# A change to a kernel

A Trainium2 kernel in raw Bass. Each change is traced through the code before it is run; then its result is given, and at the end why.

## The inputs

From the reference program:

~~~python
D_MODEL = 1024
BATCH = 1
SEQ = 512
DEPTH = 1
DEC_BATCH = 8
DEC_SEQ = 4
PAST_LEN = 1024
PAGE_SIZE = 128
HEAD_DIM = 64
NSA_WIDTH = 3 * D_MODEL // 4
NSA_HEADS = NSA_WIDTH // HEAD_DIM
NSA_GROUPS = 2
NSA_HPG = NSA_HEADS // NSA_GROUPS
CMP_LEN = 32
CMP_STRIDE = 16
CMP_HID = 64
SLC_BLOCK = 64
N_SELECT = 16
WINDOW = 512
Q_BLOCK = 64
FORCE_SCORE = 1e4
RWKV_WIDTH = 3 * D_MODEL // 4
RWKV_HEAD_DIM = 64
RWKV_HEADS = RWKV_WIDTH // RWKV_HEAD_DIM
DECAY_LORA = 64
ICL_LORA = 64
GATE_LORA = 128
RWKV_SPLITS = (RWKV_WIDTH, RWKV_WIDTH, RWKV_WIDTH, DECAY_LORA, ICL_LORA, GATE_LORA)
RWKV_PROJ = 3 * RWKV_WIDTH + DECAY_LORA + ICL_LORA + GATE_LORA
GN_EPS = 64e-5
MEM_TOKENS = 256
MEM_HEADS = 4
MEM_WIDTH = D_MODEL // 2
MEM_HEAD_DIM = MEM_WIDTH // MEM_HEADS
N_BRANCHES = 3
D_FF = ((-(-8 * D_MODEL // 3) + 255) // 256) * 256
NSA_KV_COLS = 3 * 2 * NSA_GROUPS * HEAD_DIM
RMS_EPS = 1e-6
kernel_name = 'nsa_rwkv7_memory_hybrid_step'
~~~

The reference program's inputs, by name, type and shape:

~~~text
x_prompt: float32 [1, 512, 1024]
x_sample: float32 [8, 4, 1024]
cache_cmp_k: float32 [1, 80, 128, 2, 64]
cache_cmp_v: float32 [1, 80, 128, 2, 64]
cache_slc_k: float32 [1, 80, 128, 2, 64]
cache_slc_v: float32 [1, 80, 128, 2, 64]
cache_win_k: float32 [1, 8, 512, 2, 64]
cache_win_v: float32 [1, 8, 512, 2, 64]
state_rwkv_shift: float32 [1, 8, 2560]
state_rwkv_wkv: float32 [1, 8, 12, 64, 64]
cache_mem_k: float32 [1, 8, 256, 4, 128]
cache_mem_v: float32 [1, 8, 256, 4, 128]
page_table: int32 [8, 8]
mem_prompt: float32 [1, 256, 1024]
attn_norm: float32 [1, 1024]
w_in: float32 [1, 1024, 7716]
cmp_pe_k: float32 [1, 32, 64]
cmp_w1_k: float32 [1, 2048, 64]
cmp_b1_k: float32 [1, 64]
cmp_w2_k: float32 [1, 64, 64]
cmp_pe_v: float32 [1, 32, 64]
cmp_w1_v: float32 [1, 2048, 64]
cmp_b1_v: float32 [1, 64]
cmp_w2_v: float32 [1, 64, 64]
rwkv_mu: float32 [1, 2560]
rwkv_w0: float32 [1, 768]
rwkv_w2: float32 [1, 64, 768]
rwkv_a0: float32 [1, 768]
rwkv_a2: float32 [1, 64, 768]
rwkv_g2: float32 [1, 128, 768]
rwkv_kk: float32 [1, 768]
rwkv_ka: float32 [1, 768]
rwkv_rk: float32 [1, 12, 64]
rwkv_ln_g: float32 [1, 768]
rwkv_ln_b: float32 [1, 768]
mem_norm: float32 [1, 1024]
w_mem_kv: float32 [1, 1024, 1024]
w_o_nsa: float32 [1, 768, 1024]
w_o_rwkv: float32 [1, 768, 1024]
w_o_mem: float32 [1, 512, 1024]
w_out: float32 [1, 1024, 1024]
ffn_norm: float32 [1, 1024]
w_gate: float32 [1, 1024, 2816]
w_up: float32 [1, 1024, 2816]
w_down: float32 [1, 2816, 1024]
final_norm: float32 [1024]
~~~

## The kernel

This version passes the check below. Parts that the changes do not touch are left out, as marked.

~~~python
import numpy as np
from contextlib import ExitStack
import concourse.bass as bass
from concourse import mybir
F32 = mybir.dt.float32
I32 = mybir.dt.int32
BF16 = mybir.dt.bfloat16
ALU = mybir.AluOpType
ACT = mybir.ActivationFunctionType
AX = mybir.AxisListType.X
P = 128
D = 1024
KT = D // P
TP, TS = 512, 32
T = TP + TS
HALF_T = T // 2
QT = TP // P
HD = 64
NG, HPG = 2, 6
NB, NQ = 8, 4
# ... lines 21 to 25 left out
CMP = 16
NC_P = TP // CMP - 1
NC_S = PAST // CMP - 1
PAIRS = 6
C = 64
NCH = TP // C
# ... lines 32 to 37 left out
T_Q, T_KV, T_MQ, N_IN = 0, 6, 12, 16
R_R, R_K, R_V, R_LORA, R_GD, N_RW = 0, 6, 12, 18, 19, 20
# ... lines 40 to 51 left out
SEG = {}
# ... lines 53 to 63 left out
def constants():
    c = np.zeros((P, N_CONST), np.float32)
    def put(name, a):
        lo, hi = SEG[name]
        a = np.asarray(a, np.float32)
        a = a.reshape(a.shape[0], -1)
        assert a.shape[1] == hi - lo, (name, a.shape)
        c[:a.shape[0], lo:hi] = a
    p = np.arange(P)[:, None]
    put("ident", np.eye(P))
    put("causal", np.where(np.arange(P)[None] <= p, 0, NEG))
    ends = np.arange(NC_P) * CMP + 2 * CMP - 1
    seen = ends[None, None] <= (np.arange(QT)[None, :, None] * P + p[:, :, None])
    put("cmpmask", np.where(seen, 0, NEG))
    put("cmp01", seen)
    row_b, row_q, row_real = p // 32, p % 4, (p % 32) < HPG * NQ
    tok = np.arange(TS)[None]
    new = [(tok // NQ == row_b + 4 * half) & (tok % NQ <= row_q) for half in range(2)]
    put("newmask", np.concatenate([np.where(m, 0, NEG) for m in new], 1))
    put("winfirst", np.where(np.arange(NQ)[None] >= row_q, 0, NEG))
    put("winnew", np.concatenate([np.where(m, 0, NEG) for m in new], 1))
    put("headsum", (p // HD) == (np.arange(P)[None] // HD))
    same = (row_b == row_b.T) & (row_q == row_q.T) & row_real & row_real.T
    put("samequery", same)
    put("blockno", np.tile(np.arange(1, 15), (P, 1)))
    def gram(n, allowed):
        s, t = np.arange(n)[:, None], np.arange(n)[None]
        strict, incl = allowed(s, t) & (s < t), allowed(s, t) & (s <= t)
        return np.block([[incl, strict], [incl, strict]])
    def tri(n, allowed, levels):
        t, s = np.arange(n)[:, None], np.arange(n)[None]
# ... lines 95 to 100 left out
    every = lambda s, t: (s >= 0) & (t >= 0)
    mine = lambda s, t: s // NQ == t // NQ
    put("gram_p", gram(C, every))
    put("tri_p", tri(C, every, (2, 4, 8, 16, 32)))
    put("x2t_p", np.tile(tri(C, every, (1,))[:C].T, (2, 1)))
# ... lines 106 to 112 stand in the diff
def tiles(w):
    k, m = w.shape
    return w.reshape(k // P, P, m // P, P).transpose(2, 1, 0, 3).reshape(m // P, P, k)
def layout(i):
    f = lambda n: np.asarray(i[n])
# ... lines 118 to 129 left out
    merge = np.concatenate([tiles(w_nsa), tiles(f("w_o_rwkv")[0]), tiles(f("w_o_mem")[0])], axis=2)
# ... lines 131 to 139 left out
    chunks = lambda n: f(n)[0].reshape(N_PHYS, PAGE // CMP, CMP, P).transpose(0, 3, 2, 1).reshape(N_PHYS, P, PAGE)
# ... lines 141 to 143 left out
    w1 = np.stack([f(f"cmp_w1_{n}")[0].reshape(2, CMP, HD, HD).transpose(2, 1, 0, 3) for n in "kv"], 1)
# ... lines 145 to 198 left out
def bc(ap, axis, n):
    a = ap.unsqueeze(axis)
    shape = list(a.shape)
    shape[axis] = n
    return a.to_broadcast(shape)
# ... lines 204 to 210 left out
def program(nc, A):
    with ExitStack() as ctx:
# ... lines 213 to 216 left out
        acc = [ctx.enter_context(nc.psum_tensor(f"acc{n}", [P, 2, 512], F32)) for n in range(4)]
# ... lines 218 to 229 left out
        def region(start, *shape):
            if start is None:
                start = at[0]
            n = int(np.prod(shape))
            at[0] = start + n
            assert at[0] <= 35200, at[0]
            ap = work[:, KT * T + start:KT * T + start + n]
            names = "abcd"[:len(shape)]
            if len(shape) == 1:
                return ap
            return ap.rearrange(f"p ({' '.join(names)}) -> p {' '.join(names)}",
                                **dict(zip(names[1:], shape[1:])))
        def const(name, rows=P):
            lo, hi = SEG[name]
            return cst[0:rows, lo:hi]
        def v(name, k, n=1):
            return vec[:, VEC[name] + k:VEC[name] + k + n]
        ident = const("ident")
# ... lines 248 to 272 left out
        pe_cols = region(None, 2, 16)
        b1 = region(None, 1)
        w2 = region(None, HD)
        att1 = at[0]
        w1_rows = region(att1, 2, 16, HD)
# ... lines 278 to 283 left out
        pre_bias = small[:, 94:95]
# ... lines 285 to 324 left out
        R_BT = at[0]
# ... lines 326 to 331 left out
        shift9 = region(None, 20, NB)
        shift_now = region(None, 20, 1 + NB)
# ... lines 334 to 343 left out
        pend = const("pend").rearrange("p (a c) -> p a c", a=PAIRS)
# ... lines 345 to 347 left out
        xT = region(R_BT, KT, T)
# ... lines 349 to 357 left out
        rz = region(0, 2, N_RW * T)
        def r_z(feats, i, t0, n):
            return rz[feats, :, i * T + t0:i * T + t0 + n]
# ... lines 361 to 363 left out
        XX = region(None, 2, 2, PAIRS * C).rearrange("p q x (i c) -> p q x i c", c=C)
        X = lambda par, i: XX[:, par, 0, i, :]
        XT = lambda par, i: XX[:, par, 1, i, :]
        Y = region(None, PAIRS, C)
        w_tm = region(None, PAIRS, C)
# ... lines 369 to 379 stand in the diff
        ones = region(None, P)
        assert at[0] <= att0
        yT = region(smp0, PAIRS, T)
        G = 3 * T
        assert at[0] + 2 * G <= smp1
# ... lines 385 to 405 left out
        staged, tb_mm, tv_mm, bk_rows, v_rows, gram_mm, gram_out, xt_made, x_mm, x_out, y_mm, y_out = map(
            sem, ("staged", "tb_mm", "tv_mm", "bk_rows", "v_rows", "gram_mm", "gram_out", "xt_made", "x_mm", "x_out",
# ... lines 408 to 410 left out
        fill_mm, fill_out = sem("fill_mm"), sem("fill_out")
        ws_mm, ws_out, uvb_done, uvb_used, wkv_done = map(
            sem, ("ws_mm", "ws_out", "uvb_done", "uvb_used", "wkv_done"))
# ... lines 414 to 434 left out
        cp_mm, cp_done = sem("cp_mm"), sem("cp_done")
# ... lines 436 to 445 left out
        N_FILL = N_IN + 3 * KT
        PLAN, PLANNED = {}, [0]
        def plan(key, steps):
            PLAN[key] = (PLANNED[0], PLANNED[0] + steps)
            PLANNED[0] += steps
        def filled(key):
            assert PLAN[key][1] % (2 * KT) == 0
            return PLAN[key][1] // (2 * KT)
        plan(("lo", -1), 4)
        for i in range(PAIRS):
            plan(("lo", i), 6 if i else 2)
            plan(("kn", i), 6)
        for i in range(PAIRS):
            plan(("ex", i), 28 if i else 34)
        plan(("ex", PAIRS), 10)
        assert PLANNED[0] == 2 * KT * N_IN
# ... lines 462 to 476 stand in the diff
        def leveled(c):
            return 5 * c
        qm_out = nc.dram_tensor("query_features", (P, 10, T), F32, kind="Internal").ap()
        rwkv_out = nc.dram_tensor("rwkv_rows", (P, PAIRS, T), F32, kind="Internal").ap()
        gate_rows = nc.dram_tensor("gate_rows", (36, TS), F32, kind="Internal").ap()
        gates_out = nc.dram_tensor("branch_gates", (KT, P, 3, T), F32, kind="Internal").ap()
# ... lines 483 to 487 left out
        NPC = PAGE // CMP
# ... lines 489 to 491 left out
        def _(sp):
# ... lines 493 to 522 left out
                for n in range(NPG):
                    sp.dma_start(k_pages[K_BUF[p]][:, b, n].rearrange("p k c -> p (k c)"),
                                 A["pages"][bass.ds(ids[n], 1), :, 0:3, :].rearrange("a p k c -> p (a k c)"))\
                      .then_inc(k_in[K_BUF[p]], 16)
            def window_keys(p):
# ... lines 528 to 534 stand in the diff
                    page_keys(0, 0, pages_of(0, 0))
                    page_keys(0, 1, pages_of(0, 1))
                    window_keys(0)
                n = f - N_IN
                to = (qm_out[:, f] if f < T_KV else A["kvT"][f - T_KV] if f < T_MQ else
# ... lines 540 to 542 left out
                sp.wait_ge(fill_out, 2 * f + 2)
                sp.dma_start(to, fill_now[:, f % 2, :]).then_inc(spilled[f % 2], 16)
            for n in range(2):
                sp.wait_ge(spilled[n], 16 * N_FILL // 2)
# ... lines 547 to 594 left out
        def _(pool):
# ... lines 596 to 606 left out
            store(pool.dma_start(A["win_kT_out"][:, :, 0:WIN - NQ], A["win_kT"][:, :, NQ:WIN]))
            store(pool.dma_start(A["win_v_out"][:, 0:WIN - NQ, :], A["win_v"][:, NQ:WIN, :]))
# ... lines 609 to 612 left out
            even, odd = slice(0, HD), slice(HD, P)
# ... lines 614 to 632 left out
            pool.wait_ge(tv_mm, NCH)
            own(pool.memset(v_now[even, :, 0:TS], 0.0))
            own(pool.memset(v_now[odd, :, TS:2 * TS], 0.0))
            stage(NCH, TP, TS)
            pool.wait_ge(staged, NCH + 1)
# ... lines 638 to 644 stand in the diff
            pool.dma_start(qT, qm_out[:, 0:6]).then_inc(in_back, 16)
            pool.wait_ge(o_mm, NCH + 1)
            for g in range(2):
                pool.dma_start(w1[g * HD:(g + 1) * HD].rearrange("p a c h -> p a (c h)"), A["cmp_w1"]).then_inc(cmp_in, 16)
            pool.dma_start(pe_cols, A["cmp_pe"]).then_inc(cmp_in, 16)
            pool.dma_start(b1, A["cmp_b1"]).then_inc(cmp_in, 16)
            pool.dma_start(w2, A["cmp_w2"]).then_inc(cmp_in, 16)
            pool.wait_ge(gates_stored, 16)
            for g in range(NG):
                pool.dma_start(grep[g * HD:(g + 1) * HD].rearrange("p n t -> p (n t)"),
                               bc(gate_rows[g * 18:(g + 1) * 18].rearrange("n t -> (n t)"), 0, HD)).then_inc(cmp_in, 16)
            for i in range(PAIRS):
                pool.wait_ge(wkv_sum, i + 1)
                pool.tensor_tensor(S_out[:, i], S_out[:, i], bc(pend[:, i, NCH:], 2, C), ALU.mult).then_inc(wkv_done, 1)
            pool.wait_ge(wkv_done, PAIRS)
            pool.dma_start(w1_rows, A["cmp_w1_rows"]).then_inc(cmp_in, 16)
# ... lines 661 to 671 left out
            pool.tensor_copy(q_rows[:, :, 0:HPG * NQ].rearrange("p b (r q) -> p b r q", q=NQ),
                             qT[:, :, TP:T].rearrange("p r (b q) -> p b r q", q=NQ))
            pool.tensor_copy(new_k, in_all[:, T_SK:T_WK + 1:T_WK - T_SK, TP:T])
            pool.tensor_copy(new_mq, mqT[:, :, TP:T]).then_inc(sq_done, 1)
            pool.wait_ge(sq_done, 1)
            pool.dma_start(A["win_kT_out"][:, :, WIN - NQ:WIN].rearrange("b p q -> p b q"),
                           new_k[:, 1, :].rearrange("p (b q) -> p b q", q=NQ)).then_inc(wkv_stored, 16)
            for b in range(NB):
                pool.dma_start(A["win_v_out"][b, WIN - NQ:WIN, :], v_tm[b * NQ:(b + 1) * NQ, 1, QT, :])\
                    .then_inc(wkv_stored, 16)
            pool.wait_ge(wkv_stored, 16 * (NB + 3))
# ... lines 683 to 704 left out
            for n in range(2):
                pool.wait_ge(spilled[n], 16 * N_FILL // 2)
# ... lines 707 to 722 left out
        def _(pe):
# ... lines 724 to 728 left out
            def settle():
                pe.sem_inc(pe_passed, 1)
# ... lines 731 to 782 left out
            def fill(key):
                for at_ in range(*PLAN.get(key, (0, 0))):
                    f, step = divmod(at_, 2 * KT)
                    half, k = divmod(step, KT)
                    if step == 0:
                        fill_w[0] = weights(S_IN + f)
                    if k == 0 and f:
                        pe.wait_ge(fill_out, 2 * f + half - 1)
                    mm = pe.matmul(acc[3][:, half, 0:HALF_T], fill_w[0][:, k, :], hT[:, k, half * HALF_T:(half + 1) * HALF_T],
                                   start=k == 0, stop=k == KT - 1)
                    if step == KT - 1:
                        mm.then_inc(fill_mm, 1)
                    elif step == 2 * KT - 1:
                        mm.then_inc(slot_used, 1)
# ... lines 797 to 800 left out
            for i in range(PAIRS):
# ... lines 802 to 812 left out
                tokens(2, const("headsum"), k_sq[:, i % 2, :]).then_inc(kn_mm, 1)
                fill(("kn", i))
            for i in range(PAIRS):
# ... lines 816 to 821 left out
                tokens(2, const("headsum"), rk_r[:, i % 2, :]).then_inc(bo_mm, 1)
            fill(("ex", PAIRS))
            both = lambda n: acc[n][:].rearrange("p a c -> p (a c)")
            feats = (slice(0, HD), slice(HD, P))
            def heads(n):
                return slice(0, n), slice(n, 2 * n)
            def crossed():
                for e in range(2):
                    for k in range(3):
                        yield e, 0, k, k
                        yield 1 - e, 1, k, 3 + k
            def turn_bk(c, n):
                pe.wait_ge(staged, c + 1)
                if c:
                    pe.wait_ge(x_out, solved(c))
# ... lines 837 to 856 left out
            def solve_first(c, n):
                rows, par = heads(n), c % 2
# ... lines 859 to 867 left out
            def solve_y(c, n, l):
                rows, par = heads(n), c % 2
                pe.wait_ge(x_out, solved(c) + l + 1)
# ... lines 871 to 875 left out
            def solve_x(c, n, l, last):
                rows, par = heads(n), c % 2
# ... lines 878 to 888 left out
            def from_uv(c, n):
                rows, par = heads(n), c % 2
# ... lines 891 to 908 left out
            def out_u(c, n):
                rows, par = heads(n), c % 2
                pe.wait_ge(w_out, c + 1)
                pe.wait_ge(x_out, solved(min(c, NCH)) + (6 if c < NCH else 2))
# ... lines 913 to 917 left out
            def out_y(c, n):
                par = c % 2
                for e, s, k, i in crossed():
                    mm = pe.matmul(acc[2][feats[e], s, k * C:k * C + n], uv[0:2 * n, par, i, e, :],
                                   gram[0:2 * n, par, e, i, 0:n], start=False, stop=True, skip_group_check=True)
                mm.then_inc(o_mm, 1)
            def out_s(c):
# ... lines 925 to 927 left out
                settle()
                for e, s, k, i in crossed():
                    mm = pe.matmul(acc[1][feats[e], s, k * C:(k + 1) * C], bk_tm[:, par, i, e * HD:(e + 1) * HD],
# ... lines 931 to 934 left out
            for c in range(NCH + 1):
                n, t0, levels = (C, c * C, 5) if c < NCH else (TS, TP, 1)
                turn_bk(c, n)
                fill((c, 0))
# ... lines 939 to 941 left out
                fill((c, 1))
                grams(c, n, t0, 1)
                fill((c, 2))
# ... lines 945 to 947 left out
                fill((c, 3))
                solve_first(c, n)
                fill((c, 4))
                for l in range(levels):
# ... lines 952 to 954 left out
                    fill((c, 5 + 2 * l))
                    solve_x(c, n, l, l == levels - 1)
                    fill((c, 6 + 2 * l))
            par, rows = NCH % 2, heads(TS)
# ... lines 959 to 980 stand in the diff
            out_u(NCH, TS)
            fill((NCH, 9))
            pe.wait_ge(u_out, NCH + 1)
            pe.wait_ge(u_out_odd, NCH + 1)
            settle()
            out_y(NCH, TS)
            fill((NCH, 10))
            pe.wait_ge(yt_out, NCH + 1)
            tokens(0, const("headsum"), zT[:, 0, :]).then_inc(gn_mean, 1)
            def new_states(i):
# ... lines 991 to 993 left out
                settle()
                for e in range(2):
                    mm = pe.matmul(acc[1][feats[e], i % 2, :], bk_tm[0:2 * TS, par, i, e * HD:(e + 1) * HD],
# ... lines 997 to 1000 left out
            for i in range(PAIRS):
                if i < PAIRS - 1:
                    pe.wait_ge(gn_diff, i + 1)
                    tokens(0, const("headsum"), zT[:, i + 1, :]).then_inc(gn_mean, 1)
# ... lines 1005 to 1007 left out
                tokens(2, const("headsum"), gn_sqr[:, i % 2, :]).then_inc(gn_var, 1)
                if i + 2 < PAIRS:
                    new_states(i + 2)
                fill(("gn", i))
            pe.wait_ge(wkv_sum, PAIRS)
            for i in range(PAIRS):
# ... lines 1014 to 1016 left out
                fill(("gf", i))
            pe.wait_ge(gn_done, PAIRS)
            pe.wait_ge(in_back, 48)
            for n, tile in enumerate((T_SV, T_WV)):
                for t in range(QT + 1):
                    rows = P if t < QT else TS
                    mm = pe.transpose(acc[n][0:rows, t // QT, t % QT * P:t % QT * P + P],
# ... lines 1024 to 1036 stand in the diff
                                       w1[g * HD:(g + 1) * HD, kind, c, h * HD:(h + 1) * HD],
# ... lines 1038 to 1043 stand in the diff
                mm = pe.matmul(acc[2][g * HD:(g + 1) * HD, 0, 64:64 + NC_P], w2[0:HD, :], hid[0:HD, g, 0:NC_P],
                               start=True, stop=True)
            for e in range(2):
                for g in range(NG):
                    rows = slice(e * HD + g * 32, e * HD + g * 32 + NC_P)
                    mm = pe.matmul(acc[2][rows, 1, 64 + g * HD:64 + (g + 1) * HD], hid[HD:P, g, 0:NC_P], w2[HD:P, :],
                                   start=True, stop=True)
            mm.then_inc(cp_mm, 1)
            pe.wait_ge(in_back, 64)
            for h in range(MEM_H):
                for n in range(2):
# ... lines 1055 to 1060 stand in the diff
                if t:
                    pe.wait_ge(cs_shift, t)
                settle()
                o = acc[0][:, :, 0:HPG * NC_P].rearrange("p g (r n) -> p g r n", r=HPG)
                for g in range(NG):
                    pe.matmul(o[:, g], bf_ident, bc(bf_cmp[:, t * NC_P:(t + 1) * NC_P], 1, HPG), start=True, stop=False)
                for r in range(HPG):
                    for g in range(NG):
                        gs = slice(g * HD, (g + 1) * HD)
# ... lines 1070 to 1072 left out
                fill(("cmp", t, 0))
                pe.wait_ge(cs_prob, t + 1)
                for j in range(HPG // 2):
                    mm = pe.transpose(acc[2][:, t % 2, j * P:(j + 1) * P],
                                      c_prob[:, 2 * j:2 * j + 2].rearrange("p r g n -> p (r g n)"), ident)
                mm.then_inc(cs_turn, 1)
                fill(("cmp", t, 1))
# ... lines 1080 to 1082 left out
                settle()
                for e in range(2):
                    rows = slice(e * HD, (e + 1) * HD)
                    mm = pe.matmul(acc[1][:, e, 0:3 * P], vc[rows, :], c_probT[rows].rearrange("p j t -> p (j t)"),
                                   start=True, stop=True)
                mm.then_inc(cs_out, 1)
            def compress(p):
# ... lines 1090 to 1092 left out
                settle()
                for h in range(2):
                    for c in range(CMP):
                        for g, kind in QUARTERS:
                            mm = pe.matmul(acc[2][kind * HD:(kind + 1) * HD, g, A_CONV + 1 - h:A_CONV + 1 - h + P],
                                           w1[g * HD:(g + 1) * HD, kind, c, h * HD:(h + 1) * HD],
                                           k_pages[K_BUF[p]][g * HD:(g + 1) * HD, :, :, kind, c * NPC:(c + 1) * NPC],
                                           start=c == 0 and h == 0, stop=c == CMP - 1 and h == 1, skip_group_check=True)
# ... lines 1101 to 1131 left out
            def window_scores(p):
                if p:
                    pe.wait_ge(sw_done, p)
                else:
                    pe.wait_ge(fill_out, 2 * N_FILL)
# ... lines 1137 to 1262 left out
            def branch(h, s_, parts):
                for k, (r, slot, value) in enumerate(parts):
                    for g in range(NG):
                        for b in range(4):
                            rows = slice(b * 32, (b + 1) * 32)
                            mm = pe.matmul(acc[2][rows, h, (s_ * NG + g) * HD:(s_ * NG + g + 1) * HD], sprobT[r, g, slot, rows],
                                           value(b)[r, g * HD:(g + 1) * HD], start=s_ == 0 and g == 0, stop=k == len(parts) - 1,
                                           skip_group_check=True)
# ... lines 1271 to 1290 left out
            def memory_rows(h):
                pe.wait_ge(sq_done, h + 2)
                pe.wait_ge(mk_in[h], 64)
                for n in range(MEM_H):
                    for b in range(4):
                        rows = slice(b * 32, (b + 1) * 32)
# ... lines 1297 to 1304 left out
            def memory_values(h):
# ... lines 1306 to 1309 left out
                for n in range(2):
                    for b in range(4):
                        rows = slice(b * 32, (b + 1) * 32)
# ... lines 1313 to 1456 left out
        def _(act):
# ... lines 1458 to 1500 left out
            def evict(key, first=None, last=None):
                for h in [*range(*(x // KT for x in PLAN.get(key, (0, 0))))][first:last]:
                    f, half = h // 2, h % 2
                    if half:
                        act.wait_ge(slot_used, S_IN + f + 1)
                    else:
                        act.wait_ge(fill_mm, f + 1)
                        if f >= 2:
                            act.wait_ge(spilled[f % 2], f // 2 * 16)
                    scale = HD ** -0.5 if f < T_KV else P ** -0.5 if T_MQ <= f < N_IN else 1.0
                    act.activation(fill_now[:, f % 2, half * HALF_T:(half + 1) * HALF_T], acc[3][:, half, 0:HALF_T],
                                   ACT.Copy, scale=scale).then_inc(fill_out, 1)
# ... lines 1513 to 1547 left out
            halves = lambda a, w: a[:, :, 0:3 * w].rearrange("p s (k c) -> p s k c", c=w)
            def x_copy(c, n, l, first):
                act.wait_ge(x_mm, solved(c) + l + 1)
                act.activation(XX[0:2 * n, c % 2, first:, :, 0:n],
                               acc[0][0:2 * n, first:, 0:PAIRS * C].rearrange("p x (i c) -> p x i c", c=C)[:, :, :, 0:n], ACT.Copy)\
                   .then_inc(x_out, 1)
            def u_odd(c, n):
                act.wait_ge(u_mm, c + 1)
                act.activation(uv[n:2 * n, c % 2, :, 1, :].rearrange("p (s k) c -> p s k c", k=3),
                               halves(acc[1][n:2 * n], C), ACT.Copy).then_inc(u_out_odd, 1)
            def y_copy(c, n, t0):
                act.wait_ge(o_mm, c + 1)
                act.activation(zT[:, :, t0:t0 + n].rearrange("p (s k) t -> p s k t", k=3),
                               halves(acc[2][:], C)[:, :, :, 0:n], ACT.Copy).then_inc(yt_out, 1)
            for c in range(NCH + 1):
# ... lines 1563 to 1568 left out
                evict((c, 1))
                evict((c, 2))
# ... lines 1571 to 1577 left out
                evict((c, 3))
                x_copy(c, n, 0, 0)
                evict((c, 4))
                for l in range(levels):
                    if c and l == 0:
                        y_copy(c - 1, C, t0 - C)
                    evict((c, 5 + 2 * l))
                    x_copy(c, n, l + 1, int(l == levels - 1))
                    evict((c, 6 + 2 * l))
            evict((NCH, 7))
            evict((NCH, 8))
            u_odd(NCH, TS)
            evict((NCH, 9))
            y_copy(NCH, TS, TP)
            evict((NCH, 10))
# ... lines 1593 to 1599 left out
            for i in range(PAIRS):
                act.activation(bonusT[:, i, :], bonusT[:, i, :], ACT.Identity, bias=v("lnb", i)).then_inc(gn_bonus, 1)
                if i < PAIRS - 1:
                    gn_square(i + 1)
                act.wait_ge(gn_var, i + 1)
                act.activation(h2(gn_inverse[:, i, :]), acc[2][:, :, 0:HALF_T], ACT.Ln, bias=stat[:, 21:22]).then_inc(gn_log, 1)
                evict(("gn", i))
            act.wait_ge(gn_log, PAIRS)
            for i in range(PAIRS):
# ... lines 1609 to 1618 stand in the diff
                    act.wait_ge(cs_turn, t)
                act.activation(c_prob.rearrange("p r g n -> p g r n")[:, :, :, 0:NC_P], c_shift, ACT.Exp).then_inc(cs_exp, 1)
                evict(("cmp", t, 0))
                evict(("cmp", t, 1))
                act.wait_ge(cs_out, t + 1)
                act.activation(onsaT[:, :, t * P:(t + 1) * P].rearrange("p (j e) t -> p e j t", e=2),
                               acc[1][:, :, 0:3 * P].rearrange("p e (j t) -> p e j t", j=3), ACT.Copy).then_inc(cs_o, 1)
            def pair_evict(p):
                h, r = p // 2, slice(p % 2 * HD, p % 2 * HD + HD)
                act.wait_ge(su_mm, p + 1)
                act.activation(hid_s, acc[2][:, :, A_CONV + 1:A_CONV + 1 + P].rearrange("p g (b n) -> p g b n", b=2)[:, :, :, 0:NC_S],
                               ACT.Gelu_apprx_tanh, bias=pre_bias).then_inc(sh_done, 1)
# ... lines 1631 to 1641 left out
            def att_exp(u):
# ... lines 1643 to 1647 left out
                for g in range(NG):
                    ins = act.activation(probs[u % 3][:, g, 0:w], acc[u % 2][:, g, 0:w], ACT.Exp,
                                         bias=small[:, c + g:c + g + 1], accum_out=small[:, c + 2 + g:c + 3 + g])
# ... lines 1651 to 1657 left out
            def memory_exp(t):
# ... lines 1659 to 1662 left out
                for h in range(MEM_H):
                    ins = act.activation(m_probs[t % 2][:, h, :],
                                         acc[t % 2][:, h // 2, h % 2 * MEM_T:(h % 2 + 1) * MEM_T], ACT.Exp,
                                         bias=small[:, d + h:d + h + 1], accum_out=small[:, d + 4 + h:d + 5 + h])
                ins.then_inc(ma_exp, 1)
            for u in range(N_ATT + 2):
# ... lines 1669 to 1672 left out
                if u == N_ATT:
                    for n in range(2):
                        act.wait_ge(spilled[n], 16 * N_FILL // 2)
# ... lines 1676 to 1688 left out
            def branch_exp(h, x, c0, c1):
                act.wait_ge(sx_max, 3 * h + x + 1)
                for g in range(NG):
                    at_ = 16 * h + 2 * x + g
                    ins = act.activation(scores[:, h, g, c0:c1], scores[:, h, g, c0:c1], ACT.Exp,
                                         bias=small[:, at_:at_ + 1], accum_out=small[:, at_ + 8:at_ + 9])
# ... lines 1695 to 1773 left out
        def _(dve):
# ... lines 1775 to 1780 left out
            dve.tensor_scalar(mu1, v("mu", 0, N_RW), -1.0, 1.0, ALU.mult, ALU.add).then_inc(means, 1)
            dve.tensor_scalar(ka1, v("ka", 0, PAIRS), -1.0, 1.0, ALU.mult, ALU.add).then_inc(means, 1)
# ... lines 1783 to 1809 left out
            dve.tensor_tensor(rwT[:, :, TP:T:NQ], rwT[:, :, TP:T:NQ], shift9, ALU.add).then_inc(mixed, 1)
# ... lines 1811 to 1848 left out
            halves = lambda a, w: a[:, :, 0:3 * w].rearrange("p s (k c) -> p s k c", c=w)
            split = lambda a: a.rearrange("p (s k) c -> p s k c", k=3)
            def gram_half(c, n, s, kind):
# ... lines 1852 to 1855 left out
                dve.tensor_tensor(gram[0:2 * n, c % 2, :, 3 * s:3 * s + 3, 0:2 * n],
                                  halves(acc[0][0:2 * n], P)[:, :, :, 0:2 * n],
                                  bc(bc(cst[0:2 * n, sg:sg + 2 * n], 1, 3), 1, 2), ALU.mult).then_inc(gram_out, 1)
            def x_first(c, n, kind):
                sx, rows = SEG["x2t_" + kind][0], (slice(0, n), slice(n, 2 * n))
                dve.wait_ge(gram_out, 2 * c + 2)
                for e, r in enumerate(rows):
                    a = gram[r, c % 2, e, :, n:2 * n]
                    ins = dve.tensor_tensor(a, a, bc(ident[r, r], 1, PAIRS), ALU.add)
                own(ins)
                for e, r in enumerate(rows):
                    ins = dve.tensor_tensor(XX[r, c % 2, 1, :, 0:n], gram[r, c % 2, e, :, n:2 * n],
                                            bc(cst[r, sx:sx + n], 1, PAIRS), ALU.mult)
                ins.then_inc(xt_made, 1)
            def y_mask(c, n, l, kind):
                st = SEG["tri_" + kind][0] + l * n
                dve.wait_ge(y_mm, leveled(c) + l + 1)
                dve.tensor_tensor(split(Y[0:2 * n, :, 0:n]), halves(acc[0][0:2 * n], C)[:, :, :, 0:n],
                                  bc(bc(cst[0:2 * n, st:st + n], 1, 3), 1, 2), ALU.mult).then_inc(y_out, 1)
            def w_copy(c, n):
                dve.wait_ge(w_mm, c + 1)
                dve.tensor_copy(split(w_tm[0:2 * n]), halves(acc[1][0:2 * n], C)).then_inc(w_out, 1)
            def u_even(c, n):
                dve.wait_ge(u_mm, c + 1)
                dve.tensor_copy(uv[0:n, c % 2, :, 0, :].rearrange("p (s k) c -> p s k c", k=3), halves(acc[1][0:n], C))\
                   .then_inc(u_out, 1)
            def s_next(c):
                dve.wait_ge(s_mm, c + 1)
                own(dve.tensor_tensor(split(S), halves(acc[1][:], C), split(S), ALU.add))
                dve.tensor_tensor(S, S, bc(pend[:, :, c], 2, C), ALU.mult).then_inc(s_out, 1)
            for c in range(NCH + 1):
                n, kind, levels = (C, "p", 5) if c < NCH else (TS, "s", 1)
                gram_half(c, n, 0, kind)
                if c:
                    w_copy(c - 1, C)
                gram_half(c, n, 1, kind)
                x_first(c, n, kind)
                if c:
                    u_even(c - 1, C)
                for l in range(levels):
# ... lines 1896 to 1903 stand in the diff
            dve.wait_ge(u_out_odd, NCH + 1)
            def uv_split(i):
                if i >= 2:
                    dve.wait_ge(uvb_used, i - 1)
                for e in range(2):
                    ins = dve.tensor_tensor(uv_b[0:2 * TS, i % 2, e], bc(uv[0:2 * TS, NCH % 2, i, e, :], 1, NB),
                                            bc(const("umask", 2 * TS), 2, C), ALU.mult)
                ins.then_inc(uvb_done, 1)
            def gn_difference(i):
                dve.wait_ge(gn_mean, i + 1)
                dve.scalar_tensor_tensor(h2(zT[:, i, :]), acc[0][:, :, 0:HALF_T], -1.0 / HD, h2(zT[:, i, :]),
                                         ALU.mult, ALU.add).then_inc(gn_diff, 1)
# ... lines 1916 to 1918 left out
            for i in range(PAIRS):
                dve.wait_ge(uvb_used, i + 1)
                dve.tensor_tensor(S_out[:, i], acc[1][:, i % 2, :].rearrange("p (b c) -> p b c", b=NB),
                                  S_s[:, :, i, :], ALU.add).then_inc(wkv_sum, 1)
# ... lines 1923 to 1927 left out
            for i in range(PAIRS):
# ... lines 1929 to 1932 left out
                own(dve.scalar_tensor_tensor(y, y, v("lng", i), bonusT[:, i, :], ALU.mult, ALU.add))
# ... lines 1934 to 1938 left out
            dve.tensor_copy(bf_ident, ident)
            dve.tensor_copy(bf_cmp, const("cmpmask"))
            dve.tensor_copy(bf_causal, const("causal")).then_inc(rows_done, 1)
            dve.wait_ge(rows_mm, 1)
            for n in range(2):
                dve.tensor_copy(v_tm[:, n, 0:QT, :].rearrange("p t c -> p (t c)"), acc[n][:, 0, :])
                ins = dve.tensor_copy(v_tm[0:TS, n, QT, :], acc[n][0:TS, 1, 0:P])
# ... lines 1946 to 1952 stand in the diff
                for g in range(NG):
                    rows, cols = slice(e * HD + g * 32, e * HD + g * 32 + NC_P), slice(g * HD, (g + 1) * HD)
                    ins = dve.tensor_copy(vc[rows, cols], acc[2][rows, 1, 64 + g * HD:64 + (g + 1) * HD])
            ins.then_inc(cp_done, 1)
# ... lines 1957 to 1960 left out
            for t in range(QT):
# ... lines 1962 to 1964 left out
                first_seen = const("cmp01")[:, t * NC_P:t * NC_P + 1]
                own(dve.tensor_reduce(per_head(0), s4, AX, ALU.max, negate=True))
                dve.tensor_tensor(c_shift, s4, bc(per_head(0), 3, NC_P), ALU.add).then_inc(cs_shift, 1)
                dve.wait_ge(cs_exp, t + 1)
                own(dve.tensor_reduce(per_head(12), shown, AX, ALU.add))
# ... lines 1970 to 1973 left out
                dve.tensor_tensor(shown, shown, bc(per_head(24), 3, NC_P), ALU.mult).then_inc(cs_prob, 1)
# ... lines 1975 to 1978 left out
            def pair_copy(p):
                h, r = p // 2, slice(p % 2 * HD, p % 2 * HD + HD)
# ... lines 1981 to 1987 left out
            def att_max(u):
# ... lines 1989 to 1991 left out
                dve.tensor_reduce(small[:, c:c + 2], acc[u % 2][:, :, 0:(t + 1) * P], AX, ALU.max, negate=True)\
# ... lines 1993 to 2004 left out
            def att_out(r):
                dve.wait_ge(at_pv, 2 * QT * (r + 1))
                dve.tensor_tensor(onsaT[:, r, 0:TP], acc[3][:, r % 2, :], onsaT[:, r, 0:TP], ALU.add).then_inc(at_o, 1)
# ... lines 2008 to 2036 left out
            def branch_max(h):
                sc, mx = scores[:, h], small[:, 16 * h:16 * h + 6]
                dve.wait_ge(sb_done, 2 * h + 2)
                dve.tensor_reduce(mx[:, 0:2], sc[:, :, C0:C0 + NC_S], AX, ALU.max, negate=True).then_inc(sx_max, 1)
# ... lines 2041 to 2046 left out
                dve.tensor_reduce(mx[:, 2:4], sc[:, :, W0:WN0 + TS], AX, ALU.max, negate=True).then_inc(sx_max, 1)
                dve.wait_ge(sx_exp, 3 * h + 1)
                own(dve.reciprocal(pick, small[:, 16 * h + 8:16 * h + 10]))
                dve.tensor_tensor(imp[:, :, 0:NC_S], sc[:, :, C0:C0 + NC_S], bc(pick, 2, NC_S), ALU.mult).then_inc(si_in, 1)
# ... lines 2051 to 2074 left out
            def scale_out(h):
# ... lines 2076 to 2081 left out
                dve.tensor_tensor(o_rows[:, h], acc[2][:, h, 0:6 * HD].rearrange("p (s d) -> p s d", d=HD),
                                  bc(inv, 2, HD), ALU.mult).then_inc(so_done, 1)
            def combine(h):
# ... lines 2085 to 2096 left out
                dve.tensor_tensor(onsaT[:, :, TP + h * 16:TP + (h + 1) * 16].rearrange("p r (b q) -> p b r q", q=NQ),
                                  f3(0), f3(2), ALU.add).then_inc(sf_done, 1)
# ... lines 2099 to 2150 left out
            def add(j, columns=slice(0, 2)):
                x = h2(x1T[:, j, :])[:, columns, :]
                dve.tensor_tensor(x, acc[j % 2][:, columns, 0:HALF_T], x, ALU.add).then_inc(x1_added, 1)
# ... lines 2154 to 2207 left out
~~~

## The check

Each version is built for the chip and then run in the instruction-level simulator with its race detector on. The run must end, and the outputs must be finite and agree with the reference within bounds. A version can fail by a data race, a semaphore race, a deadlock, NaN or inf, wrong values, a read of memory that it has not written, or a refusal by the build. The simulator fills memory that was never written with NaN and refuses most reads of bytes that still belong to an earlier tile.

## Change 1, to the kernel above

~~~diff
--- before.py
+++ after.py
@@ -106,7 +106,7 @@
     put("gram_s", gram(TS, mine))
     put("tri_s", tri(TS, mine, (2,)))
     put("x2t_s", np.tile(tri(TS, mine, (1,))[:TS].T, (2, 1)))
-    put("umask", ((np.arange(2 * TS)[:, None] % TS) // NQ) == np.arange(NB)[None])
+    put("umask", ((p % TS) // NQ) == np.arange(NB)[None])
     t = np.arange(T)
     put("reset", np.tile(np.where(t < TP, t % C != 0, (t - TP) % NQ != 0), (P, 1)))
     return c
@@ -369,11 +369,12 @@
         bk_tm = region(None, 2, PAIRS, P)
         uv = region(None, 2, PAIRS, 2 * C).rearrange("p q i (e c) -> p q i e c", e=2)
         S = region(None, PAIRS, C)
-        wT_s = region(None, PAIRS, TS)
+        w_s = region(None, PAIRS, C)
         assert at[0] <= 32800
         S_s = region(R_V * T, NB, PAIRS, C)
         S_out = region(scan0, PAIRS, NB, C)
         assert at[0] <= smp1 + 7168
+        w_all = region(R_BT, 2, NB, C)
         uv_b = region(R_BT, 2, 2, NB * C).rearrange("p q e (b c) -> p q e b c", b=NB)
         mT = region(3072, KT, T)
         prod = region(None, T)
@@ -462,15 +463,21 @@
         for c in range(NCH):
             for r, n in {0: 1, 2: 2, 3: 3, 4: 2, 5: 1, 6: 2, 7: 1, 8: 2, 9: 1, 10: 2, 11: 1, 12: 2, 13: 1, 14: 1}.items():
                 plan((c, r), n)
-        for r, n in {0: 2, 2: 2, 3: 4, 4: 2, 6: 4, 7: 4, 8: 4, 9: 4, 10: 6}.items():
+        for r, n in {0: 2, 2: 2, 3: 4, 4: 2, 6: 4, 7: 8, 8: 4, 9: 3, 10: 3}.items():
             plan((NCH, r), n)
         for i in range(PAIRS):
             plan(("gn", i), 4)
         for i in range(PAIRS):
             plan(("gf", i), 4)
+        for n in range(4):
+            plan(("bias", n), 1)
+        for c in range(CMP):
+            plan(("conv", c), 1)
+        plan(("gelu", 0), 4)
+        plan(("rows", 0), 4)
         for t in range(QT):
-            plan(("cmp", t, 0), 16)
-            plan(("cmp", t, 1), 16)
+            plan(("cmp", t, 0), 13)
+            plan(("cmp", t, 1), 12)
         assert PLANNED[0] == 2 * KT * N_FILL
         def solved(c):
             return 6 * c
@@ -528,7 +535,7 @@
                 for b in range(2):
                     sp.dma_start(k_win[K_BUF[p]][:, b, :], A["win_kT"][2 * p + b]).then_inc(k_in[K_BUF[p]], 16)
             for f in range(N_FILL):
-                if f == N_FILL - 7:
+                if f == N_FILL - 5:
                     sp.wait_ge(consts_in, 48)
                     sp.wait_ge(cp_mm, 2)
                     sp.wait_ge(wkv_stored, 32)
@@ -638,7 +645,7 @@
             pool.dma_start(S_s, A["state_in"]).then_inc(rw_in, 16)
             pool.wait_ge(s_out, NCH)
             pool.dma_start(A["wkv_p"], S).then_inc(wkv_stored, 16)
-            pool.wait_ge(ws_mm, 1)
+            pool.wait_ge(ws_mm, PAIRS)
             for n in range(2):
                 pool.wait_ge(spilled[n], 16 * N_IN // 2)
             pool.dma_start(kvT, A["kvT"].rearrange("n p t -> p n t")).then_inc(in_back, 16)
@@ -959,22 +966,26 @@
             pe.wait_ge(rw_in, 64)
             pe.wait_ge(s_out, NCH)
             pe.wait_ge(yt_out, NCH)
+            pe.wait_ge(x_out, solved(NCH) + 2)
+            settle()
+            for i in range(PAIRS):
+                if i >= 4:
+                    pe.wait_ge(ws_out, i - 3)
+                for e in range(2):
+                    mm = pe.matmul(acc[i % 4 // 2][feats[e], i % 2, :], r_z(feats[e], i, TP, TS), S_s[feats[e], :, i, :],
+                                   start=True, stop=True)
+                mm.then_inc(ws_mm, 1)
+            fill((NCH, 7))
+            pe.wait_ge(ws_out, PAIRS)
             settle()
             for e, s, k, i in crossed():
-                y_w = acc[2][feats[e], s, k * C:(k + 1) * C].rearrange("p (w t) -> p w t", w=2)
-                for b in range(NB):
-                    mm = pe.matmul(y_w[:, :, b * NQ:(b + 1) * NQ], S_s[feats[e], b, i, :],
-                                   r_z(feats[e], i, TP + b * NQ, NQ), start=k == 0 and b == 0, stop=False,
-                                   skip_group_check=True)
-            mm.then_inc(ws_mm, 1)
-            fill((NCH, 7))
-            pe.wait_ge(ws_out, 1)
-            settle()
-            for e, s, k, i in crossed():
-                mm = pe.matmul(acc[1][rows[1 - e], s, k * C:(k + 1) * C], wT_s[feats[e], i, :], ident[feats[e], feats[e]],
+                r_rows, z_rows = slice(e * HD, e * HD + TS), slice(e * HD + TS, (e + 1) * HD)
+                pe.matmul(acc[1][rows[1 - e], s, k * C:(k + 1) * C], ident[z_rows, z_rows], w_s[z_rows, i, :],
+                          start=k == 0, stop=False, skip_group_check=True)
+                mm = pe.matmul(acc[2][feats[e], s, k * C:k * C + TS], w_s[r_rows, i, :], ident[r_rows, r_rows],
                                start=k == 0, stop=False, skip_group_check=True)
             mm.then_inc(ws_mm, 1)
-            pe.wait_ge(ws_mm, 2)
+            pe.wait_ge(ws_mm, PAIRS + 1)
             settle()
             from_uv(NCH, TS)
             fill((NCH, 8))
@@ -1024,13 +1035,17 @@
                                       in_all[:, tile, t * P:t * P + rows], ident)
             mm.then_inc(rows_mm, 1)
             pe.wait_ge(cmp_in, 128)
-            pe.wait_ge(fill_out, 2 * filled(("gf", PAIRS - 1)))
             for n in range(16):
                 for kind in range(2):
-                    mm = pe.matmul(acc[3][kind * HD:(kind + 1) * HD, 1, 0:1], w1_rows[:, kind, n, :], pe_cols[:, kind, n:n + 1],
-                                   start=n == 0, stop=n == 15)
+                    mm = pe.matmul(acc[0][kind * HD:(kind + 1) * HD, 1, 2 * P:2 * P + 1], w1_rows[:, kind, n, :],
+                                   pe_cols[:, kind, n:n + 1], start=n == 0, stop=n == 15, skip_group_check=True)
+                if n % 4 == 3 and n < 15:
+                    fill(("bias", n // 4))
             mm.then_inc(cp_mm, 1)
+            fill(("bias", 3))
             for c in range(CMP):
+                if c:
+                    fill(("conv", c - 1))
                 for h in range(2):
                     for g, kind in QUARTERS:
                         mm = pe.matmul(acc[2][kind * HD:(kind + 1) * HD, g, 0:NC_P],
@@ -1038,6 +1053,8 @@
                                        in_all[g * HD:(g + 1) * HD, (T_CK, T_CV)[kind], h * CMP + c:TP - (1 - h) * CMP:CMP],
                                        start=c == 0 and h == 0, stop=c == CMP - 1 and h == 1)
             mm.then_inc(cp_mm, 1)
+            fill(("conv", CMP - 1))
+            fill(("gelu", 0))
             pe.wait_ge(cp_done, 2)
             settle()
             for g in range(NG):
@@ -1055,6 +1072,7 @@
                     mm = pe.transpose(acc[0][:, h // 2, (h % 2 * 2 + n) * P:(h % 2 * 2 + n + 1) * P],
                                       mem_tm[:, n, h * P:(h + 1) * P], ident)
             mm.then_inc(rows_mm, 1)
+            fill(("rows", 0))
             pe.wait_ge(rows_done, 4)
             pe.wait_ge(cp_done, 4)
             for t in range(QT):
@@ -1609,10 +1627,16 @@
                 act.activation(gn_inverse[:, i, :], gn_inverse[:, i, :], ACT.Exp, scale=-0.5).then_inc(gn_inv, 1)
             for i in range(PAIRS):
                 evict(("gf", i))
+            for n in range(4):
+                evict(("bias", n))
+            for c in range(CMP):
+                evict(("conv", c))
             act.wait_ge(cp_mm, 2)
             act.wait_ge(cp_done, 1)
             act.wait_ge(y_stored, 16 * (PAIRS + 1))
             act.activation(hid[:, :, 0:NC_P], acc[2][:, :, 0:NC_P], ACT.Gelu_apprx_tanh, bias=pre_bias).then_inc(cp_done, 1)
+            evict(("gelu", 0))
+            evict(("rows", 0))
             for t in range(QT):
                 act.wait_ge(cs_shift, t + 1)
                 if t:
@@ -1896,8 +1920,12 @@
                     y_mask(c, n, l, kind)
                     if c and l == 0:
                         s_next(c - 1)
-            dve.wait_ge(ws_mm, 1)
-            dve.tensor_copy(split(wT_s), halves(acc[2][:], C)[:, :, :, TS:2 * TS]).then_inc(ws_out, 1)
+            for i in range(PAIRS):
+                dve.wait_ge(ws_mm, i + 1)
+                own(dve.tensor_tensor(w_all[:, i % 2], acc[i % 4 // 2][:, i % 2, :].rearrange("p (b c) -> p b c", b=NB),
+                                      bc(const("umask"), 2, C), ALU.mult))
+                dve.tensor_reduce(w_s[:, i, :], w_all[:, i % 2].rearrange("p b c -> p c b"), AX, ALU.add).then_inc(ws_out, 1)
+            dve.wait_ge(ws_out, PAIRS)
             w_copy(NCH, TS)
             u_even(NCH, TS)
             dve.wait_ge(u_out, NCH + 1)
@@ -1946,7 +1974,7 @@
             ins.then_inc(rows_done, 2)
             dve.wait_ge(cp_mm, 1)
             dve.wait_ge(cmp_in, 128)
-            dve.tensor_tensor(pre_bias, acc[3][:, 1, 0:1], b1, ALU.add).then_inc(cp_done, 1)
+            dve.tensor_tensor(pre_bias, acc[0][:, 1, 2 * P:2 * P + 1], b1, ALU.add).then_inc(cp_done, 1)
             dve.wait_ge(cp_mm, 3)
             dve.tensor_copy(kcT[:, 0:NC_P], acc[2][:, 0, 64:64 + NC_P]).then_inc(cp_done, 1)
             for e in range(2):
~~~

### Trace

1. Hunks in order.
- `umask` is built for 128 rows instead of 64.
- `wT_s` (6x32) becomes `w_s` (6x64). `w_all` (2x8x64) is new at `R_BT`.
- `plan` gets new counts for `(NCH, r)`, new keys bias, conv, gelu and rows, and smaller cmp counts.
- The SP fence moves from f=33 to f=35.
- Pool waits `ws_mm` 6 instead of 1.
- PE state products go to acc[0] and acc[1], then through identity matmuls to acc[1] and acc[2].
- PE bias products move from acc[3] bank 1 to acc[0] bank 1, column 256, and the `fill_out` wait is dropped. Fills are interleaved.
- ACT gets the matching evicts.
- DVE masks and reduces into `w_s`, and reads `pre_bias` from acc[0].

2. `umask`: `p` is [128,1], so `(p % TS)//NQ == arange(8)` is [128,8]. The old reader, `const("umask", 2 * TS)`, gets the same 64 rows. Row e*64+w*32+t gets b=t//4. Closed.

3. Space: `w_s` adds 192 fp32 elements and stays under `assert at[0] <= 32800`. The regions before XX are partly left out, so the total cannot be formed. `w_all` is 1024 elements from `R_BT`, inside the 2048 of `uv_b`. Could DVE's first `w_all` write hit a live reader of the old bytes at `R_BT`? It follows `ws_mm` 1, after every scan-phase PE read up to the last solve. The exact earlier occupant is left out. The later `uv_b` writes follow `dve.wait_ge(ws_out, PAIRS)`.

4. State products, first stage. For i=0, `r_z(feats[e],0,TP,TS)` gives 64 stationary columns (w,t) and `S_s[feats[e],:,0,:]` streams 8x64=512 columns into one 2 KiB bank, at partitions e*64. K starts at 0 or 64, which is legal. Banks for i=0..5 are acc0/0, acc0/1, acc1/0, acc1/1, acc0/0, acc0/1. i=4 waits `ws_out` 1 and i=5 waits `ws_out` 2, so their banks have been read.
Are acc[0] and acc[1] free at i=0? `x_out` reaches 6*8+2=50 after the last `x_copy`, and PE waits for that. `s_out` NCH follows `s_next(7)`, the last printed acc[1] reader. Closed.

5. DVE side. For i=2, `w_all[:,0]` is rewritten after the reduce of i=0. `own` of the i=1 multiply lies between them, and the Trainium skill's TensorE page calls DVE strict FIFO, so the reduce has finished. The body of `own` is left out. The multiply has one PSUM input. The reduce runs over b, and for row (w,t) keeps only b=t//4, giving w_s[e*64+w*32+t, i, c], the wanted product. All 128 rows of the bank are written by e=0 and e=1. Closed.

6. Second stage. `z_rows` is 32..64 or 96..128, legal 32-row starts. `ident[z_rows,z_rows]` with `w_s[z_rows,i,:]` gives [32 tokens, 64] in `rows[1-e]`, as the old transpose did. `w_s[r_rows,i,:]` with the identity gives [64, 32] at `k*C:k*C+TS` of acc[2]. The old w=1 columns are no longer written, and `y_copy` takes only 0:n=32. For k=0 `start` clears the bank in the written quadrants. For k=1,2 the columns have clear bits and are overwritten. Do different row tiles meet in one bank and quadrant? acc[1] bank s: e=0 goes to quadrant 1 and e=1 to quadrant 0. acc[2]: e=0 goes to quadrants 0,1 and e=1 to 2,3. No, and `pe.wait_ge(ws_mm, PAIRS + 1)` (6+1=7) stands before `from_uv`. Closed.

7. Pool: `ws_mm` 6 means all reads of `r_z` at TP are complete before `kvT` is loaded. Later `ws_mm` reaches 7, so the wait is sound.

8. Plan sums. First part 256. Chunks 22*8=176. NCH row: 2+2+4+2+4+8+4+3+3=32, as before. gn and gf 48, so 512. New: 4+16+4+4=28, and cmp 4*25=100. Total 640=16*40=2*KT*N_FILL. The assertion holds.

9. Fill cycles. Half h=64 covers steps 512..519 and is evicted at conv 3. h=65 ends at 528, in conv 11. h=66 ends at 536, in gelu. Step 528 needs `fill_out` 65, met by conv 3's evict. Step 536 needs 66, met by conv 11's. Both are before ACT's `wait_ge(cp_mm, 2)`. h=66 is evicted after the Gelu, and PE's Gelu wait comes after `fill(("gelu",0))`, which needs no eviction of h=66. In `(NCH,7)`, step 448 needs `fill_out` 55, met at `(NCH,3)`. No cycle.

10. SP fence at f=35: it needs `cp_mm` 2, reached near step 531, and `wkv_stored` 32. ACT would stall on `spilled[1]` only when evicting f=37, well after. No deadlock in printed lines.

11. Bias in acc[0] bank 1. PE first runs the transposes `acc[n][0:rows, t // QT, ...]` for n=0,1. For n=0, t=4, that is `acc[0][0:32, 1, 0:128]`, bank 1, quadrant 0. The last increments `rows_mm`. DVE then waits `rows_mm` 1 and reads `acc[n][0:TS, 1, 0:P]` for n=0: the same bank and quadrant.
PE's next lines are `pe.wait_ge(cmp_in, 128)` and the matmul into `acc[0][kind * HD:..., 1, 2 * P:2 * P + 1]`. Kind 0 writes partitions 0..63, so quadrant 0 of bank 1. Does anything hold it until DVE's copy is finished?

12. Candidates. `cmp_in` counts w1 2, pe_cols, b1, w2, grep 2 and w1_rows: 8*16=128. The last is issued after `wkv_done`, which depends on DVE's `wkv_sum`, earlier in DVE's program than the `v_tm` copies. It gives no order. `rows_done` is awaited by PE only with the value 4, after the memory transposes. The old wait on `fill_out` orders ACT and is gone. `fill(("bias", n))` comes only after four bias rounds, and waits on ACT. So PE's bias writes and DVE's read of acc[0] bank 1 are unordered.

13. The bytes differ (column 256 against 0..127), so no value is overwritten. The Trainium skill's PSUM page says that two engines on one bank and quadrant collide whatever the columns, and that a colliding reader mostly gets wrong data. The old target, acc[3] bank 1, was not touched by this DVE copy, and the removed wait held PE off until its ACT reader had finished.

14. Rest: DVE's `pre_bias` read follows `cp_mm` 1. Later acc[0] bank 1 writes by the memory transposes follow `cp_done` 2, after that read. ACT's Gelu waits `cp_done` 1. Closed.

15. Ranking: the recurrent-state rewrite and the fill schedule close. The one fault is the bias matmul in acc[0] bank 1 beside DVE's `v_tm` copy from that bank, with no semaphore between them on any schedule. A check that counts bank conflicts as races should stop there. The forecast is a data race, with the doubt that only the bank, not the bytes, is shared.

Verdict before the run: it fails with a data race (chance of passing: 24 in 100).

### Result

The version was refused by the build.

~~~text
AssertionError: matmul: the stationary operand (lhsT) lowers to [[39552, 64], [10880, 2], [1, 32]], which must be a [K, M] pattern with exactly one free dimension (got 3 dims including the partition dim); slice or rearrange lhsT so its free dims merge (the compiler back end: "RHS AP can only have one free dimension")
  line 2233, in kernel: program(nc, aps)
  line 729, in program: @block.tensor
  line 975, in _: mm = pe.matmul(acc[i % 4 // 2][feats[e], i % 2, :], r_z(feats[e], i, TP, TS), S_s[feats[e], :, i, :],
~~~

## Trying a fix

The message refuses the stationary operand of the first-stage state product: [64, 2, 32] with steps 39552, 10880 and 1. `r_z` slices `rz[feats, :, ...]`, so its two planes lie N_RW * T = 20 * 544 = 10880 elements apart, and planes of 32 tokens cannot merge. Change 1 made this operand stationary; the old line streamed it, where two free dimensions are allowed. Trace step 4 counted 64 columns and missed their layout. A repair has to supply one free dimension and keep row e*64+w*32+t. One matmul per plane into its own 32 partitions does so without a copy or more space. The other new stationaries, `ident[z_rows, z_rows]` and `w_s[r_rows, i, :]`, already have one free dimension. Separately, steps 11 to 13 hold: the bias products share a bank and quadrant with DVE's `v_tm` copy, so PE also waits for `rows_done` 3.

~~~diff
--- before.py
+++ after.py
@@ -973,6 +973,8 @@
                     pe.wait_ge(ws_out, i - 3)
                 for e in range(2):
-                    mm = pe.matmul(acc[i % 4 // 2][feats[e], i % 2, :], r_z(feats[e], i, TP, TS), S_s[feats[e], :, i, :],
-                                   start=True, stop=True)
+                    for w in range(2):
+                        w_rows = slice(e * HD + w * TS, e * HD + (w + 1) * TS)
+                        mm = pe.matmul(acc[i % 4 // 2][w_rows, i % 2, :], r_z(feats[e], i, TP, TS)[:, w, :],
+                                       S_s[feats[e], :, i, :], start=True, stop=True)
                 mm.then_inc(ws_mm, 1)
             fill((NCH, 7))
@@ -1036,4 +1038,5 @@
             mm.then_inc(rows_mm, 1)
             pe.wait_ge(cmp_in, 128)
+            pe.wait_ge(rows_done, 3)
             for n in range(16):
                 for kind in range(2):
~~~

Each stationary becomes [64, 32] with unit step. The four outputs of a pair cover quadrants 0 to 3 once, so each `start=True` clears only its own quadrant, and the last matmul still carries `ws_mm`. `rows_done` reaches 1 + 2 = 3 once DVE has only `rows_mm` 1 to wait for, so no cycle arises. Risks are the 32-row second-stage matmuls at partition 96, the unseen occupant at `R_BT`, and the new fill schedule behind left-out lines. Chance of passing: 72 in 100.

The patched version passed the check.

The run confirms that one matmul per plane builds and that the rewritten state path agrees with the reference; it was not run on a chip. The patch cures the refusal. The `rows_done` wait of 3 gives up the overlap of the first bias products with the `v_tm` copies. No run tested it alone, so its need is not proven. Going back to `acc[3]` bank 1 with the removed `fill_out` wait would not be enough beside the new fills: `fill(("conv", 4))` begins to write that bank at column 0, and PE waits for `cp_done` only after `fill(("gelu", 0))`, so nothing printed would hold that write until DVE has read the bias sum for `pre_bias`.

## Why change 1 failed

The deciding rule comes from the message: a stationary operand needs exactly one free dimension. Before the change the same helper fed the moving operand, and the stationary operand was `S_s[feats[e], b, i, :]`, which has one free dimension. Swapping the operands brought the strided pattern under the rule. `S_s[feats[e], :, i, :]` keeps two free dimensions as the moving operand and is accepted.

On a chip. The build refuses this version, so no program exists and nothing reaches a chip.

The trace in hindsight. Step 4 went wrong. It checked only the partition start of the stationary operand and assumed that two separated runs could be one lhsT. The printed `rz` region and the `:` inside `r_z` show the gap, and the removed line had `r_z` as the moving operand, so the change of role was visible.

Step 15 repeats the error when it says that the recurrent-state rewrite closes, and its forecast of a data race missed the refusal by the build. The runs do not count against step 5: the patched version keeps those DVE lines unchanged and passed.

The second fault, from steps 11 to 13, is likely but was never run, because the build stopped first and the patched version already waits for `rows_done` 3 before the bias products. With that wait DVE has finished its read of `acc[0]` bank 1 when PE writes there. Whether the check would have reported the pair without it stays open.

To carry over. When a change turns a moving matmul operand into the stationary one, write out its lowered pattern from the region's shape and check that its free dims merge into one. A helper that keeps a strided axis can be legal in one role and refused in the other.
